# A change to a kernel

A Trainium2 kernel in raw Bass. Each change is traced through the code before it is run; then its result is given, and at the end why.

## The inputs

From the reference program:

~~~python
D_MODEL = 1024
BATCH = 1
SEQ = 1024
DEPTH = 1
GDN_HEADS = 4
GDN_DK = 128
GDN_DV = 128
GDN_CONV = 4
GDN_CHUNK = 64
HG_HEADS = 4
HG_DF = 128
HG_DI = 128
HG_CHUNK = 16
N_BRANCH = 2
NORM_EPS = 1e-6
GDN_QK = GDN_HEADS * GDN_DK
GDN_V = GDN_HEADS * GDN_DV
HG_F = HG_HEADS * HG_DF
HG_I = HG_HEADS * HG_DI
SPLIT_SIZES = [2 * GDN_QK + GDN_V,
               GDN_HEADS,
               GDN_HEADS,
               GDN_V,
               HG_F,
               HG_F,
               HG_I,
               HG_I,
               N_BRANCH * D_MODEL]
IN_COLS = sum(SPLIT_SIZES)
SPLIT_IDX = [int(v) for v in np.cumsum(SPLIT_SIZES)[:-1]]
kernel_name = "hybrid_gdn_hgrn2_gated_merge"
_drawn_inputs = setup_inputs
def setup_inputs(seed: int = 0) -> dict:
    key = jax.random.key(seed)
    ks = jax.random.split(key, 12)
    f32 = jnp.float32
    x = jax.random.normal(ks[0], (BATCH, SEQ, D_MODEL), f32)
    norm_w = 1.0 + 0.02 * jax.random.normal(ks[1], (DEPTH, D_MODEL), f32)
    w_in = jax.random.normal(ks[2], (DEPTH, D_MODEL, IN_COLS), f32) * D_MODEL ** -0.5
    conv_w = jax.random.normal(ks[3], (DEPTH, GDN_CONV, 2 * GDN_QK + GDN_V), f32) * GDN_CONV ** -0.5
    a_log = jnp.log(jax.random.uniform(ks[4], (DEPTH, GDN_HEADS), f32, 1.0, 16.0))
    dt = jnp.exp(jax.random.uniform(ks[5], (DEPTH, GDN_HEADS), f32, np.log(1e-3), np.log(1e-1)))
    dt_bias = dt + jnp.log(-jnp.expm1(-dt))
    gdn_norm_w = 1.0 + 0.02 * jax.random.normal(ks[6], (DEPTH, GDN_DV), f32)
    hg_lb_logits = 0.1 * jax.random.normal(ks[7], (DEPTH, HG_F), f32)
    hg_norm_w = 1.0 + 0.02 * jax.random.normal(ks[8], (DEPTH, HG_DI), f32)
    w_branch = jax.random.normal(ks[9], (DEPTH, N_BRANCH, GDN_V, D_MODEL), f32) * GDN_V ** -0.5
    w_out = jax.random.normal(ks[10], (DEPTH, D_MODEL, D_MODEL), f32) * D_MODEL ** -0.5
    final_norm_w = 1.0 + 0.02 * jax.random.normal(ks[11], (D_MODEL,), f32)
    return {"x": x, "norm_w": norm_w, "w_in": w_in, "conv_w": conv_w, "a_log": a_log,
            "dt_bias": dt_bias, "gdn_norm_w": gdn_norm_w, "hg_lb_logits": hg_lb_logits,
            "hg_norm_w": hg_norm_w, "w_branch": w_branch, "w_out": w_out,
            "final_norm_w": final_norm_w}
def setup_inputs(seed=0):
    import zlib
    import numpy as np
    out = dict(_drawn_inputs(seed))
    spreads = {}
    factors = {'norm_w': 3.095, 'gdn_norm_w': 8.0, 'hg_norm_w': 8.0, 'final_norm_w': 2.827}
    for name, (base, spread) in spreads.items():
        noise = np.random.default_rng([zlib.crc32(name.encode()), seed]).standard_normal(out[name].shape)
        drawn = base * np.exp(spread * noise) if base else spread * noise
        out[name] = __import__('jax').numpy.asarray(drawn.astype(out[name].dtype))
    for name, factor in factors.items():
        out[name] = (out[name] * factor).astype(out[name].dtype)
    return out
~~~

## The kernel

This version passes the check below. Parts that the changes do not touch are left out, as marked.

~~~python
from contextlib import ExitStack
import concourse.bass as bass
from concourse import mybir
F32 = mybir.dt.float32
F32R = mybir.dt.float32r
I32 = mybir.dt.int32
ALU = mybir.AluOpType
ACT = mybir.ActivationFunctionType
P = 128
TOK = 1024
DM = 1024
NT = TOK // P
KS = DM // P
H = 4
HALF = 512
EPS = 1e-6
LV = 7
QSCALE = float(P) ** -0.5
MM = 3 * KS
S_AB, S_QKV, S_HQF, S_HI, S_ZA, S_ZB, S_MERGE = 0, 1, 13, 21, 25, 29, 33
S_OUT = S_MERGE + 3 * KS
NS = S_OUT + KS
RING = 3
def first_group(s):
    if s < S_MERGE:
        return 2 * s
    d, r = divmod(s - S_MERGE, 3)
    return 2 * S_MERGE + 8 * d + 2 * r
def end_group(s):
    return first_group(s + 1)
ALL_GROUPS = first_group(S_OUT)
def bass_hybrid_gdn_hgrn2(nc, xT, xtok, w_tiles, params, fnorm, consts, out):
    with ExitStack() as ctx:
        def place(name, shape, dt, offset):
            return nc.alloc_sbuf_tensor_at(name, shape, dt, offset=offset)
        def stack(top):
            def sb(name, shape, dt=F32):
                size = 4
                for n in shape[1:]:
                    size *= n
                t = place(name, shape, dt, top[0])
                top[0] += (size + 31) // 32 * 32
                return t
            return sb
        def sem(name):
            return ctx.enter_context(nc.semaphore(name))
        top = [(nc.sbuf_base + 31) // 32 * 32]
        sb = stack(top)
        xhi = sb("xhi", [P, KS, TOK], F32R)
        xlo = sb("xlo", [P, KS, TOK], F32R)
        ring0 = top[0]
        whi = [sb(f"whi{i}", [P, KS, P], F32R) for i in range(RING)]
        wlo = [sb(f"wlo{i}", [P, KS, P], F32R) for i in range(RING)]
        wraw = [sb(f"wraw{i}", [P, KS, P]) for i in range(2)]
        rms0 = top[0]
        rms = sb("rms", [P, TOK])
        cst = sb("cst", [P, 3 * P + (2 * LV - 1) * 64])
        ones = sb("ones", [P, P])
# ... lines 59 to 61 left out
        ident, tri, pair_mask = cst[:, 0:P], cst[:, P:2 * P], cst[:, 2 * P:3 * P]
# ... lines 63 to 67 left out
        eps, one = col[:, 0:1], col[:, 1:2]
        nega = col[0:H, 2:3]
        lb, omlb, lbe = col[:, 4:8], col[:, 8:12], col[:, 16:20]
        gcs, gle, kdc = col[:, 12:16], col[:, 16:20], col[:, 20:24]
        ssh, rh = col[:, 24:40].rearrange("p (t e) -> p t e", e=2), col[:, 40:48]
        arena = top[0]
        SLOT = 3 * HALF * 4
        X = place("X", [P, 9, 3 * HALF], F32, arena)
        xraw = place("xraw", [P, KS, TOK], F32, arena)
        work = arena + 56 * 1024
        w1 = [work]
        sb = stack(w1)
        pre = sb("pre", [P, 3 + TOK])
        conv = [sb(f"conv{i}", [P, HALF]) for i in range(2)]
        sqx = [sb(f"sqx{i}", [P, TOK]) for i in range(2)]
        ab = sb("ab", [64, TOK])
        ab1 = sb("ab1", [H, TOK])
        ab2 = sb("ab2", [H, TOK])
        gb = sb("gb", [64, TOK])
        w2 = [work]
        sb = stack(w2)
        sq = sb("sq", [P, 2, HALF])
# ... lines 90 to 93 left out
        AT = sb("AT", [P, H, P])
        QK = sb("QK", [P, H, P])
        T = sb("T", [P, H, P])
        TT = sb("TT", [P, H, P])
        X0 = sb("X0", [P, HALF])
        vnew = sb("vnew", [P, H, P])
        S = sb("S", [P, H, P])
        U = [sb(f"U{i}", [P, H, P]) for i in range(1, LV)]
        w3 = [work]
        sb = stack(w3)
# ... lines 104 to 107 left out
        sb = stack(w3b)
        QP = [sb(f"QP{i}", [P, H, P]) for i in range(2)]
        KR = [sb(f"KR{i}", [P, H, P]) for i in range(2)]
        FF = [sb(f"FF{i}", [P, H, P]) for i in range(2)]
        TOT = sb("TOT", [P, H * P])
        HA = sb("HA", [P, H, P])
        kdt = sb("kdt", [P, H, P])
        HS = sb("HS", [P, H, P])
# ... lines 116 to 122 left out
        gateb = place("gateb", [P, TOK], F32, work + 40960)
        wohi = place("wohi", [P, KS, DM], F32R, work)
        wolo = place("wolo", [P, KS, DM], F32R, arena + 4 * SLOT)
        hat = [ring0 + 4096 * t for t in range(6)] + [rms0, work + 40960]
        hres = [place(f"hres{t}", [P, DM], F32, hat[t]) for t in range(NT)]
        scr = place("scr", [P, DM], F32, arena)
        fnw = place("fnw", [P, DM], F32, arena + 4096)
        assert max(w1[0], w2[0], w3b[0], work + 45056) <= nc.sbuf_usable_end
        B = [ctx.enter_context(nc.psum_tensor(f"bank{i}", [P, HALF], F32)) for i in range(8)]
        s_prm, s_cst, s_fn = sem("s_prm"), sem("s_cst"), sem("s_fn")
        s_x = [sem(f"x_landed{k}") for k in range(KS)]
        s_w = [sem("w_landed0"), sem("w_landed1")]
        s_res = [sem(f"res_landed{t}") for t in range(NT)]
        x_sq, x_hi, x_lo = sem("x_sq"), sem("x_hi"), sem("x_lo")
        ss_done, rms_done = sem("ss_done"), sem("rms_done")
        w_hi, w_lo = sem("w_hi"), sem("w_lo")
        acc_done = sem("acc_done")
# ... lines 140 to 143 left out
        tap_done, conv_done, silu_done = sem("tap_done"), sem("conv_done"), sem("silu_done")
        ab_row, ab_act, gb_row, gb_turned = sem("ab_row"), sem("ab_act"), sem("gb_row"), sem("gb_turned")
        sq_done, ssq_done, rs_done, qk_norm = sem("sq_done"), sem("ssq_done"), sem("rs_done"), sem("qk_norm")
        gcum_done, dif_done, kv_turned, att_done = (
            sem("gcum_done"), sem("dif_done"), sem("kv_turned"), sem("att_done"))
        dec_done, egr_done, kdc_done, v_out = sem("dec_done"), sem("egr_done"), sem("kdc_done"), sem("v_out")
        decm_done, kg_done = sem("decm_done"), sem("kg_done")
        tt_first, tt_turned, t_first = sem("tt_first"), sem("tt_turned"), sem("t_first")
        qk_ready, u_psum, u_ready, t_psum, t_ready = (
            sem("qk_ready"), sem("u_psum"), sem("u_ready"), sem("t_psum"), sem("t_ready"))
        kd_ready = sem("kd_ready")
        ks_done, x0_done, tx_done, vn_done = sem("ks_done"), sem("x0_done"), sem("tx_done"), sem("vn_done")
        o_done, su_done, s_ready, oa_out = sem("o_done"), sem("su_done"), sem("s_ready"), sem("oa_out")
        hi_turned, hi_out = sem("hi_turned"), sem("hi_out")
# ... lines 158 to 169 left out
        def rows(t):
            return slice(P * t, P * (t + 1))
        def qkv(t):
            return X[:, t + 1, :].rearrange("p (c n) -> p c n", n=P)
        def blocks(ap, s):
            return ap.rearrange("p h (b e s) -> p (h b) e s", e=2, s=s)
        def packed(ap, s):
            return ap.rearrange("p (b s) -> p b s", s=s)
        def even_odd(ap, s):
            return ap.rearrange("p h (b e s) -> p h b e s", e=2, s=s)
        def mask(m, s):
            return m.rearrange("p (b s) -> p b s", s=s)[:, None, :, :].broadcast_to([P, 2, 64 // s, s])
        def pair(g):
            return slice(2 * g, 2 * g + 2)
        def by_head(ap):
            return ap[:, :, None].broadcast_to([P, H, P])
        def totals(lv, t, g=None):
            if lv == 0:
                tot = FF[t % 2][:].rearrange("p h n -> p (h n)")
            else:
                at = sum(H * P >> i for i in range(1, lv))
                tot = TOT[:, at:at + (H * P >> lv)]
            if g is not None:
                n = 2 * P >> lv
                tot = tot[:, n * g:n * (g + 1)]
            return tot.rearrange("p (b e) -> p b e", e=2)
        def level(t, lv, g):
            return (t * (LV - 1) + lv - 1) * 2 + g + 1
        def hlevel(t, lv, g):
            return (t * LV + lv) * 2 + g + 1
        def out_of_bank(eng, g):
            eng.wait_ge(acc_out[g % 2], g // 2 + 1)
        def leave(eng):
            eng.drain().then_inc(phase, 1)
        def enter(eng, n):
            eng.wait_ge(phase, 4 * n)
        block = ctx.enter_context(nc.Block())
        @block.sync
        def _(sp):
            def load_w(s):
                if s >= 2:
                    sp.wait_ge(w_hi, s - 1)
                    sp.wait_ge(w_lo, s - 1)
                sp.dma_start(wraw[s % 2][:].rearrange("p k n -> p (k n)"), w_tiles[s]).then_inc(s_w[s % 2], 16)
            sp.dma_start(prm[:], params).then_inc(s_prm, 16)
            sp.dma_start(xraw[:, 0, :], xT[0:P, :]).then_inc(s_x[0], 16)
            load_w(0)
            for k in range(1, KS):
                sp.dma_start(xraw[:, k, :], xT[P * k:P * (k + 1), :]).then_inc(s_x[k], 16)
                if k == 4:
                    load_w(1)
            sp.dma_start(cst[:], consts).then_inc(s_cst, 16)
            for s in range(2, NS):
                load_w(s)
            sp.wait_ge(acc_done, ALL_GROUPS)
            sp.wait_ge(m_done, 2 * KS)
            for t in range(NT):
                sp.dma_start(hres[t][:], xtok[rows(t), :]).then_inc(s_res[t], 16)
            sp.wait_ge(m_hi, KS)
            sp.wait_ge(m_lo, KS)
            sp.dma_start(fnw[:], fnorm).then_inc(s_fn, 16)
            for t in range(NT):
                sp.wait_ge(h_out, t + 1)
                sp.dma_start(out[rows(t), :], hres[t][:]).then_inc(stored, 16)
            sp.wait_ge(stored, 16 * NT)
        @block.tensor
        def _(pe):
            def gemm(s, n0=0, n1=2 * MM):
                for n in range(n0, n1):
                    half, m = divmod(n, MM)
                    k, term = divmod(m, 3)
                    g = first_group(s) + half
                    if n == 0:
                        pe.wait_ge(w_hi, s + 1)
                        pe.wait_ge(w_lo, s + 1)
                    if m == 0:
                        pe.wait_ge(acc_out[g % 2], g // 2)
                    w = wlo if term == 2 else whi
                    x = xlo if term == 1 else xhi
                    mm = nc.tensor.matmul(B[g % 2][:], w[s % RING][:, k, :], x[:, k, HALF * half:HALF * (half + 1)],
                                          start=(m == 0), stop=(m == MM - 1))
                    if m == MM - 1:
                        mm.then_inc(acc_done, 1)
            def square_sums(src, banks):
                for i, b in enumerate(banks):
                    mm = nc.tensor.matmul(B[b][:], ones[:], src[:, i, :], start=True, stop=True)
                return mm
# ... lines 257 to 259 left out
            for k in range(KS):
                pe.wait_ge(x_hi, k + 1)
                pe.wait_ge(x_lo, k + 1)
                for half in range(2):
                    part = slice(HALF * half, HALF * (half + 1))
                    for term in range(3):
                        w = wlo if term == 2 else whi
                        x = xlo if term == 1 else xhi
                        mm = nc.tensor.matmul(B[half][:], w[0][:, k, :], x[:, k, part],
                                              start=(k == 0 and term == 0), stop=(k == KS - 1 and term == 2))
                    if k == KS - 1:
                        mm.then_inc(acc_done, 1)
                pe.wait_ge(x_sq, k + 1)
                for half in range(2):
                    part = slice(HALF * half, HALF * (half + 1))
                    nc.tensor.matmul(B[2 + half][:], ones[:], sqx[k % 2][:, part],
                                     start=(k == 0), stop=(k == KS - 1)).then_inc(ss_done, 1)
            for s in range(S_QKV, S_HQF):
                for half in range(2):
                    gemm(s, MM * half, MM * (half + 1))
                if s == 4:
# ... lines 281 to 288 left out
            def fill(t, n, upto=2 * MM):
                n = min(n, upto - fed[t])
                gemm(S_HQF + t, fed[t], fed[t] + n)
                fed[t] += n
            def norm_sums(t):
                pe.wait_ge(sq_done, t + 1)
                if t:
                    pe.wait_ge(kd_ready, t)
                    pe.wait_ge(v_out, t)
                nc.tensor.matmul(B[2][:], ones[:], sq[:, 0, :], start=True, stop=True)
                nc.tensor.matmul(B[4][:], ones[:], sq[:, 1, :], start=True, stop=True).then_inc(ssq_done, 1)
            def decay_sums(t):
                if t:
                    pe.wait_ge(s_ready, t)
                if t >= 2:
                    pe.wait_ge(oa_out, t - 1)
                nc.tensor.matmul(B[3][:, 0:H], tri, gb_col[:, t, 0, :], start=True, stop=True)
                for h in range(H):
                    mm = nc.tensor.matmul(B[5][:, P * h:P * (h + 1)],
                                          gb_col[:, t, 0, h:h + 1].broadcast_to([P, P]), tri, start=True, stop=True)
                mm.then_inc(gcum_done, 1)
            def new_values(t):
                pe.wait_ge(x0_done, t + 1)
                pe.wait_ge(t_ready, level(t, LV - 1, 1))
                for h in range(H):
                    mm = nc.tensor.matmul(B[3][:, P * h:P * (h + 1)], TT[:, h, :], X0[:, P * h:P * (h + 1)],
                                          start=True, stop=True)
                mm.then_inc(tx_done, 1)
# ... lines 317 to 335 left out
            for t in range(NT):
# ... lines 337 to 361 left out
                for lv in range(1, LV):
                    s = 1 << lv
                    for g in range(2):
                        if lv == 1:
                            pe.wait_ge(t_first, t + 1)
                        else:
                            pe.wait_ge(t_ready, level(t, lv - 1, g))
                        for i in range(2):
                            h = 2 * g + i
                            mm = nc.tensor.matmul(packed(B[6 + g][:, 64 * i:64 * (i + 1)], s), AT[:, h, :],
                                                  blocks(T[:, h:h + 1, :], s)[:, :, 0, :], start=True, stop=True)
                        mm.then_inc(u_psum, 1)
                        fill(t, 1, upto)
                    for g in range(2):
                        pe.wait_ge(u_ready, level(t, lv, g))
                        for i in range(2 if lv < LV - 1 else 0):
                            h = 2 * g + i
                            nc.tensor.matmul(packed(B[6 + g][:, 128 + 64 * i:128 + 64 * (i + 1)], s), TT[:, h, :],
                                             blocks(U[lv - 1][:, h:h + 1, :], s)[:, :, 0, :], start=True, stop=True)
                        for i in range(2):
                            h = 2 * g + i
                            mm = nc.tensor.matmul(packed(B[6 + g][:, 256 + 64 * i:256 + 64 * (i + 1)], s),
                                                  U[lv - 1][:, h, :], blocks(TT[:, h:h + 1, :], s)[:, :, 1, :],
                                                  start=True, stop=True)
                        mm.then_inc(t_psum, 1)
                        fill(t, 2, upto)
                    if lv == 1 and not last:
# ... lines 389 to 434 left out
                def fill(n):
                    n = min(n, MM * (t % 2 + 1) - fed[0])
                    gemm(S_ZA + t // 2, fed[0], fed[0] + n)
                    fed[0] += n
# ... lines 439 to 511 left out
                                                      stop=(h == H - 1 and term == 2))
                        mm.then_inc(acc_done, 1)
            def out_product(t, k, e, last):
                part = slice(HALF * e, HALF * (e + 1))
                for term in range(3):
                    m = xlo if term == 1 else xhi
                    w = wolo if term == 2 else wohi
                    mm = nc.tensor.matmul(B[t][:], m[:, k, P * t:P * (t + 1)], w[:, k, part],
                                          start=(k == 0 and term == 0), stop=(k == KS - 1 and term == 2))
                if last:
                    mm.then_inc(out_done, 1)
            pe.wait_ge(acc_out[0], ALL_GROUPS // 2)
            pe.wait_ge(acc_out[1], ALL_GROUPS // 2)
            for k in range(KS):
                pe.wait_ge(m_hi, k + 1)
                pe.wait_ge(m_lo, k + 1)
                pe.wait_ge(w_hi, S_OUT + k + 1)
                pe.wait_ge(w_lo, S_OUT + k + 1)
                for t in range(NT):
                    out_product(t, k, 0, k == KS - 1)
            for t in range(NT):
                pe.wait_ge(h_res, t + 1)
                for k in range(KS):
                    out_product(t, k, 1, k == KS - 1)
        def split_target(s):
            if s < S_OUT:
                return whi[s % RING][:], wlo[s % RING][:]
            k = s - S_OUT
            cut = "p (k n) -> p k n"
            return wohi[:, k, :].rearrange(cut, k=KS), wolo[:, k, :].rearrange(cut, k=KS)
        def split_waits(eng, s):
            eng.wait_ge(s_w[s % 2], 16 * (s // 2 + 1))
            if s >= S_OUT:
                eng.wait_ge(acc_done, ALL_GROUPS)
            elif s >= RING:
                eng.wait_ge(acc_done, end_group(s - RING))
        @block.scalar
        def _(act):
            def link(ins, n=[0]):
                n[0] += 1
                ins.then_inc(astep, 1)
                act.wait_ge(astep, n[0])
            def split_hi(s):
                split_waits(act, s)
                nc.scalar.activation(split_target(s)[0], wraw[s % 2][:], ACT.Identity).then_inc(w_hi, 1)
# ... lines 557 to 560 left out
            for k in range(KS):
                act.wait_ge(s_x[k], 16)
                nc.scalar.activation(xhi[:, k, :], xraw[:, k, :], ACT.Identity, scale=nw[:, k:k + 1]).then_inc(x_hi, 1)
                if k >= 2:
                    act.wait_ge(ss_done, 2 * (k - 1))
                nc.scalar.activation(sqx[k % 2][:], xraw[:, k, :], ACT.Square).then_inc(x_sq, 1)
            split_hi(1)
            act.wait_ge(ss_done, 2 * KS)
            for half in range(2):
                part = rms[:, HALF * half:HALF * (half + 1)]
                link(nc.scalar.activation(part, B[2 + half][:], ACT.Ln, bias=eps, scale=1.0 / DM))
                nc.scalar.activation(part, part, ACT.Exp, scale=-0.5).then_inc(rms_done, 1)
            nc.scalar.activation(nega, alog, ACT.Exp).then_inc(ab_act, 1)
            act.wait_ge(ab_row, 1)
            nc.scalar.activation(lbe, lbe, ACT.Exp).then_inc(ab_act, 1)
            act.wait_ge(ab_row, 2)
            link(nc.scalar.activation(ab2[:], ab2[:], ACT.Exp))
            nc.scalar.activation(ab2[:], ab2[:], ACT.Ln, bias=one[0:H]).then_inc(ab_act, 1)
            nc.scalar.activation(ab[32:32 + H, :], ab[32:32 + H, :], ACT.Exp, scale=-1.0).then_inc(ab_act, 1)
            split_hi(2)
            def silu(u):
                s, half = S_QKV + u // 2, u % 2
                act.wait_ge(conv_done, u + 1)
                c = s - S_QKV
                dst = X[:, 4 * half + 1:4 * half + 5, P * c:P * (c + 1)]
                nc.scalar.activation(dst, conv[half][:].rearrange("p (t n) -> p t n", n=P),
                                     ACT.Silu).then_inc(silu_done, 1)
# ... lines 588 to 599 left out
            leave(act)
            enter(act, 1)
            nc.scalar.preload_act_table_set("natural_log_exp_and_others")
            def norms(t):
                if t:
                    act.wait_ge(qk_norm, t)
                nc.scalar.activation(sq[:].rearrange("p g n -> p (g n)"), X[:, t + 1, 0:2 * HALF],
                                     ACT.Square).then_inc(sq_done, 1)
                act.wait_ge(ssq_done, t + 1)
                for i, b in ((0, 2), (1, 4)):
                    link(nc.scalar.activation(sq[:, i, :], B[b][:], ACT.Ln, bias=eps))
                    nc.scalar.activation(sq[:, i, :], sq[:, i, :], ACT.Exp, scale=-0.5).then_inc(rs_done, 1)
            def decays(t):
                act.wait_ge(dif_done, t + 1)
                nc.scalar.activation(dec[t % 2][:], dec[t % 2][:], ACT.Exp).then_inc(dec_done, 1)
                nc.scalar.activation(egr[t % 2][:].rearrange("p h n -> p (h n)"), B[5][:], ACT.Exp).then_inc(egr_done, 1)
                nc.scalar.activation(kdc, gle, ACT.Exp).then_inc(kdc_done, 1)
            norms(0)
            decays(0)
            for t in range(NT + 1):
                if t < NT:
                    act.wait_ge(kv_turned, t + 1)
                    nc.scalar.activation(vtok[:], B[4][:], ACT.Identity).then_inc(v_out, 1)
                if t:
                    act.wait_ge(o_done, t)
                    nc.scalar.activation(X[:, t - 1, 2 * HALF:3 * HALF], B[5][:], ACT.Identity).then_inc(oa_out, 1)
                if t < NT:
                    act.wait_ge(tt_turned, t + 1)
                    nc.scalar.activation(T[:].rearrange("p h n -> p (h n)"), B[6][:], ACT.Identity).then_inc(t_first, 1)
                if t < NT - 1:
                    norms(t + 1)
                if t < NT:
                    split_hi(S_HQF + t + 2)
                if t < NT - 1:
                    decays(t + 1)
            leave(act)
            enter(act, 2)
            def out_squares(u, src):
                if u:
                    act.wait_ge(o_nrm, u)
                nc.scalar.activation(nrm[:].rearrange("p (a b) -> p a b", b=P), src, ACT.Square).then_inc(o_sq, 1)
                act.wait_ge(o_ss, u + 1)
                link(nc.scalar.activation(nrm[:], B[3][:], ACT.Ln, bias=eps, scale=1.0 / P))
                nc.scalar.activation(nrm[:], nrm[:], ACT.Exp, scale=-0.5).then_inc(o_rs, 1)
            def hi_copy(u):
                act.wait_ge(hi_turned, u + 1)
                c, half = divmod(u, 2)
                nc.scalar.activation(hitok[:, 4 * half:4 * half + 4, c, :],
                                     B[2][:].rearrange("p (t n) -> p t n", n=P), ACT.Identity).then_inc(hi_out, 1)
# ... lines 649 to 657 left out
            def z_gate(u):
                out_of_bank(act, 2 * S_ZA + u)
                nc.scalar.activation(sg[u % 2][:], zr[u % 2][:], ACT.Sigmoid).then_inc(z_sig, 1)
            def forget(t):
                tile = X[:, 4:8, P * t:P * (t + 1)]
                if t >= 2:
                    act.wait_ge(hk_turned, t - 1)
                nc.scalar.activation(KR[t % 2][:], tile, ACT.Sigmoid, scale=-1.0).then_inc(hf_sig, 1)
                nc.scalar.activation(FF[t % 2][:], tile, ACT.Sigmoid).then_inc(hf_sig, 1)
# ... lines 667 to 722 left out
            def split_lo(s):
                split_waits(pool, s)
                pool.wait_ge(w_hi, s + 1)
                hi, lo = split_target(s)
                nc.gpsimd.tensor_tensor(lo, wraw[s % 2][:], hi.bitcast(F32), ALU.subtract).then_inc(w_lo, 1)
# ... lines 728 to 737 left out
            def mask_decays(t):
                pool.wait_ge(dec_done, t + 1)
                nc.gpsimd.tensor_tensor(dec[t % 2][:], dec[t % 2][:], tri[:, None, :].broadcast_to([P, H, P]),
                                        ALU.mult).then_inc(decm_done, 1)
# ... lines 742 to 774 left out
            def complement(t):
                pool.wait_ge(hf_sig, 2 * t + 1)
                nc.gpsimd.tensor_tensor(KR[t % 2][:], KR[t % 2][:], by_head(omlb), ALU.mult).then_inc(hk_lb, 1)
# ... lines 778 to 808 left out
        def _(dve):
            V = nc.vector
            steps = [0]
            def link(ins):
                steps[0] += 1
                ins.then_inc(dstep, 1)
                dve.wait_ge(dstep, steps[0])
            def take(g, dst, rows_=P):
                dve.wait_ge(acc_done, g + 1)
                half = g % 2
                r = rms[0:rows_, HALF * half:HALF * (half + 1)]
                b = B[half][0:rows_, :]
                if len(dst.shape) == 3:
                    r, b = (a.rearrange("p (t n) -> p t n", n=P) for a in (r, b))
                V.tensor_tensor(dst, b, r, ALU.mult).then_inc(acc_out[half], 1)
            dve.wait_ge(s_prm, 16)
            V.memset(pre[:, 0:3], 0.0)
            link(V.memset(gb[:], 0.0))
            V.tensor_tensor(lbe, lbl, lbl, ALU.subtract).then_inc(ab_row, 1)
            for k in range(KS):
                dve.wait_ge(x_hi, k + 1)
                V.scalar_tensor_tensor(out=xlo[:, k, :], in0=xraw[:, k, :], scalar=nw[:, k:k + 1],
                                       in1=xhi[:, k, :].bitcast(F32), op0=ALU.mult,
                                       op1=ALU.subtract).then_inc(x_lo, 1)
            dve.wait_ge(rms_done, 2)
            take(0, ab[:, 0:HALF], 64)
            take(1, ab[:, HALF:TOK], 64)
            def decays(n):
                if n == 0:
                    dve.wait_ge(acc_out[0], 1)
                    dve.wait_ge(acc_out[1], 1)
                    V.tensor_scalar(ab1[:], ab[0:H, :], dtb, 0.0, ALU.add, ALU.max)
                    link(V.tensor_scalar(ab2[:], ab[0:H, :], dtb, None, ALU.add))
                    link(V.tensor_scalar(gb[0:H, :], ab2[:], -1.0, None, ALU.mult))
                    V.tensor_tensor(ab2[:], ab2[:], gb[0:H, :], ALU.min).then_inc(ab_row, 1)
                elif n == 1:
                    dve.wait_ge(ab_act, 1)
                    link(V.tensor_scalar(nega, nega, -1.0, None, ALU.mult))
                    dve.wait_ge(ab_act, 3)
                    link(V.tensor_tensor(ab1[:], ab1[:], ab2[:], ALU.add))
                    V.tensor_scalar(gb[0:H, :], ab1[:], nega, None, ALU.mult).then_inc(gb_row, 1)
                elif n == 2:
                    dve.wait_ge(ab_act, 4)
                    link(V.tensor_scalar(ab[32:32 + H, :], ab[32:32 + H, :], 1.0, None, ALU.add))
                    V.reciprocal(gb[32:32 + H, :], ab[32:32 + H, :]).then_inc(gb_row, 1)
                elif n == 3:
                    link(V.reciprocal(lb, lbe))
                    link(V.tensor_tensor(lbe, lbe, lb, ALU.mult))
                    link(V.tensor_tensor(lb, lbe, lbe, ALU.subtract))
                    V.tensor_scalar(omlb, lb, -1.0, 1.0, ALU.mult, ALU.add)
                elif n == 8:
                    dve.wait_ge(gb_turned, 1)
                    V.tensor_copy(gb_col[:], B[4][:].rearrange("p (t e n) -> p t e n", t=NT, n=32)[:, :, :, 0:H]
                                  ).then_inc(gb_turned, 1)
# ... lines 863 to 878 left out
            leave(dve)
            enter(dve, 1)
            def norm_q(t):
                dve.wait_ge(rs_done, 2 * t + 1)
                q = X[:, t + 1, 0:HALF]
                V.scalar_tensor_tensor(out=q, in0=q, scalar=QSCALE, in1=sq[:, 0, :], op0=ALU.mult, op1=ALU.mult)
            def norm_k(t):
                dve.wait_ge(rs_done, 2 * t + 2)
                k = X[:, t + 1, HALF:2 * HALF]
                V.tensor_tensor(k, k, sq[:, 1, :], ALU.mult).then_inc(qk_norm, 1)
            def differences(t, heads, last):
                dve.wait_ge(gcum_done, t + 1)
                if not last:
                    link(V.tensor_copy(gcs, B[3][:, 0:H]))
                for h in heads:
                    V.tensor_scalar(dec[t % 2][:, h, :], B[5][:, P * h:P * (h + 1)], gcs[:, h:h + 1], 0.0,
                                    ALU.subtract, ALU.min)
                if last:
                    V.tensor_tensor(gle, B[5][:].rearrange("p (h n) -> p h n", n=P)[:, :, P - 1], gcs,
                                    ALU.subtract).then_inc(dif_done, 1)
            def new_values(t):
                dve.wait_ge(tx_done, t + 1)
                V.tensor_tensor(vnew[:], B[3][:].rearrange("p (h n) -> p h n", n=P), by_head(gb_col[:, t, 1, :]),
                                ALU.mult).then_inc(vn_done, 1)
            def new_state(t):
                dve.wait_ge(su_done, t + 1)
                for h in range(H):
                    ins = V.scalar_tensor_tensor(out=S[:, h, :], in0=S[:, h, :], scalar=egr[t % 2][:, h, P - 1:P],
                                                 in1=B[3][:, P * h:P * (h + 1)], op0=ALU.mult, op1=ALU.add)
                ins.then_inc(s_ready, 1)
            norm_q(0)
            norm_k(0)
            differences(0, (0, 1), False)
            differences(0, (2, 3), True)
            for t in range(NT):
                if t:
                    new_values(t - 1)
                dve.wait_ge(att_done, t + 1)
                dve.wait_ge(decm_done, t + 1)
                for h in range(H):
# ... lines 919 to 938 left out
                for lv in range(1, LV):
# ... lines 940 to 945 left out
                    for g in range(2):
                        dve.wait_ge(t_psum, level(t, lv, g))
                        if lv < LV - 1:
                            even = blocks(T[:, pair(g), :], s)[:, :, 0, :]
                            V.tensor_tensor(even, packed(B[6 + g][:, 128:256], s), even, ALU.add)
                        odd = blocks(TT[:, pair(g), :], s)[:, :, 1, :]
                        V.tensor_tensor(odd, packed(B[6 + g][:, 256:384], s), odd, ALU.add).then_inc(t_ready, 1)
                    if t < NT - 1:
                        if lv == 2:
                            differences(t + 1, (0, 1), False)
                        if lv == 3:
                            differences(t + 1, (2, 3), True)
                            norm_q(t + 1)
                        if lv == 4:
                            norm_k(t + 1)
                    if lv == 4:
                        take(2 * (S_HQF + t), X[:, t, 0:HALF])
                    if lv == 5:
# ... lines 964 to 983 left out
            def take_z(u):
                if u >= 2:
                    dve.wait_ge(z_y, u - 1)
                take(2 * S_ZA + u, zr[u % 2][:])
# ... lines 988 to 1000 left out
            def new_hstate(t):
                dve.wait_ge(hs_done, t + 1)
                for h in range(H):
                    ins = V.scalar_tensor_tensor(out=HS[:, h, :], in0=HS[:, h, :], scalar=TOT[:, 504 + h:505 + h],
                                                 in1=B[7][:, P * h:P * (h + 1)], op0=ALU.mult, op1=ALU.add)
                ins.then_inc(hs_ready, 1)
# ... lines 1007 to 1054 left out
            def split_y(br, h):
                dve.wait_ge(y_hi, H * br + h + 1)
                if br:
                    y, cut = X[:, h, 0:TOK], "p n -> p n"
                    hi, lo = yhi[br][:, h, :], ylo[br][:, h, :]
                else:
                    y = X[:, 0:NT, 2 * HALF + P * h:2 * HALF + P * (h + 1)]
                    hi, lo = (a[:, h, :].rearrange("p (t n) -> p t n", n=P) for a in (yhi[br], ylo[br]))
                V.tensor_tensor(lo, y, hi.bitcast(F32), ALU.subtract).then_inc(y_lo, 1)
            def take_gate(d, r, half):
                take(first_group(S_MERGE + 3 * d + r) + half,
                     (gateb if r else merged[d])[:, HALF * half:HALF * (half + 1)])
# ... lines 1067 to 1117 left out
    for lv in range(LV):
# ... lines 1119 to 1127 left out
def kernel(**inputs):
# ... lines 1129 to 1141 left out
    def tiles(w):
        return list(w.reshape(w.shape[0] // P, P, w.shape[1] // P, P).transpose(2, 1, 0, 3))
# ... lines 1144 to 1159 left out
    aps = [nc.dram_tensor(n, v.shape, mybir.dt.from_np(v.dtype), kind="ExternalInput").ap()
           for n, v in arrays.items()]
    out = nc.dram_tensor("out", (TOK, DM), F32, kind="ExternalOutput").ap()
# ... lines 1163 to 1166 left out
~~~

## The check

Each version is built for the chip and then run in the instruction-level simulator with its race detector on. The run must end, and the outputs must be finite and agree with the reference within bounds. A version can fail by a data race, a semaphore race, a deadlock, NaN or inf, wrong values, a read of memory that it has not written, or a refusal by the build. The simulator fills memory that was never written with NaN and refuses most reads of bytes that still belong to an earlier tile.

## Change 1, to the kernel above

~~~diff
--- before.py
+++ after.py
@@ -80,6 +80,7 @@
         pre = sb("pre", [P, 3 + TOK])
         conv = [sb(f"conv{i}", [P, HALF]) for i in range(2)]
         sqx = [sb(f"sqx{i}", [P, TOK]) for i in range(2)]
+        sqa = sb("sqa", [P, TOK])
         ab = sb("ab", [64, TOK])
         ab1 = sb("ab1", [H, TOK])
         ab2 = sb("ab2", [H, TOK])
@@ -123,7 +124,7 @@
         gateb = place("gateb", [P, TOK], F32, work + 40960)
         wohi = place("wohi", [P, KS, DM], F32R, work)
         wolo = place("wolo", [P, KS, DM], F32R, arena + 4 * SLOT)
-        hat = [ring0 + 4096 * t for t in range(6)] + [rms0, work + 40960]
+        hat = [base + 4096 * k for base in (work, arena + 4 * SLOT) for k in range(RING)] + [rms0, work + 40960]
         hres = [place(f"hres{t}", [P, DM], F32, hat[t]) for t in range(NT)]
         scr = place("scr", [P, DM], F32, arena)
         fnw = place("fnw", [P, DM], F32, arena + 4096)
@@ -133,7 +134,7 @@
         s_x = [sem(f"x_landed{k}") for k in range(KS)]
         s_w = [sem("w_landed0"), sem("w_landed1")]
         s_res = [sem(f"res_landed{t}") for t in range(NT)]
-        x_sq, x_hi, x_lo = sem("x_sq"), sem("x_hi"), sem("x_lo")
+        x_sq, x_hi, x_lo, sq_added = sem("x_sq"), sem("x_hi"), sem("x_lo"), sem("sq_added")
         ss_done, rms_done = sem("ss_done"), sem("rms_done")
         w_hi, w_lo = sem("w_hi"), sem("w_lo")
         acc_done = sem("acc_done")
@@ -144,13 +145,14 @@
         tap_done, conv_done, silu_done = sem("tap_done"), sem("conv_done"), sem("silu_done")
         ab_row, ab_act, gb_row, gb_turned = sem("ab_row"), sem("ab_act"), sem("gb_row"), sem("gb_turned")
         sq_done, ssq_done, rs_done, qk_norm = sem("sq_done"), sem("ssq_done"), sem("rs_done"), sem("qk_norm")
-        gcum_done, dif_done, kv_turned, att_done = (
-            sem("gcum_done"), sem("dif_done"), sem("kv_turned"), sem("att_done"))
+        gcum_done, gcs_out, dif_done, kv_turned, att_done = (
+            sem("gcum_done"), sem("gcs_out"), sem("dif_done"), sem("kv_turned"), sem("att_done"))
         dec_done, egr_done, kdc_done, v_out = sem("dec_done"), sem("egr_done"), sem("kdc_done"), sem("v_out")
         decm_done, kg_done = sem("decm_done"), sem("kg_done")
         tt_first, tt_turned, t_first = sem("tt_first"), sem("tt_turned"), sem("t_first")
         qk_ready, u_psum, u_ready, t_psum, t_ready = (
             sem("qk_ready"), sem("u_psum"), sem("u_ready"), sem("t_psum"), sem("t_ready"))
+        tt_psum, tt_ready = sem("tt_psum"), sem("tt_ready")
         kd_ready = sem("kd_ready")
         ks_done, x0_done, tx_done, vn_done = sem("ks_done"), sem("x0_done"), sem("tx_done"), sem("vn_done")
         o_done, su_done, s_ready, oa_out = sem("o_done"), sem("su_done"), sem("s_ready"), sem("oa_out")
@@ -195,6 +197,8 @@
             return tot.rearrange("p (b e) -> p b e", e=2)
         def level(t, lv, g):
             return (t * (LV - 1) + lv - 1) * 2 + g + 1
+        def turned(t, lv, g):
+            return (t * (LV - 2) + lv - 1) * 2 + g + 1
         def hlevel(t, lv, g):
             return (t * LV + lv) * 2 + g + 1
         def out_of_bank(eng, g):
@@ -203,6 +207,11 @@
             eng.drain().then_inc(phase, 1)
         def enter(eng, n):
             eng.wait_ge(phase, 4 * n)
+        def wout(k):
+            if k < RING:
+                i = (S_OUT + k) % RING
+                return [w[i][:].rearrange("p k n -> p (k n)") for w in (whi, wlo)]
+            return wohi[:, k, :], wolo[:, k, :]
         block = ctx.enter_context(nc.Block())
         @block.sync
         def _(sp):
@@ -242,7 +251,7 @@
                     if n == 0:
                         pe.wait_ge(w_hi, s + 1)
                         pe.wait_ge(w_lo, s + 1)
-                    if m == 0:
+                    if m == 0 and s > S_QKV:
                         pe.wait_ge(acc_out[g % 2], g // 2)
                     w = wlo if term == 2 else whi
                     x = xlo if term == 1 else xhi
@@ -265,16 +274,17 @@
                     for term in range(3):
                         w = wlo if term == 2 else whi
                         x = xlo if term == 1 else xhi
-                        mm = nc.tensor.matmul(B[half][:], w[0][:, k, :], x[:, k, part],
+                        mm = nc.tensor.matmul(B[4 + half][:], w[0][:, k, :], x[:, k, part],
                                               start=(k == 0 and term == 0), stop=(k == KS - 1 and term == 2))
                     if k == KS - 1:
                         mm.then_inc(acc_done, 1)
-                pe.wait_ge(x_sq, k + 1)
-                for half in range(2):
-                    part = slice(HALF * half, HALF * (half + 1))
-                    nc.tensor.matmul(B[2 + half][:], ones[:], sqx[k % 2][:, part],
-                                     start=(k == 0), stop=(k == KS - 1)).then_inc(ss_done, 1)
-            for s in range(S_QKV, S_HQF):
+            gemm(S_QKV, 0, 12)
+            for half in range(2):
+                pe.wait_ge(sq_added, KS - 1 + half)
+                nc.tensor.matmul(B[2 + half][:], ones[:], sqa[:, HALF * half:HALF * (half + 1)],
+                                 start=True, stop=True).then_inc(ss_done, 1)
+            gemm(S_QKV, 12)
+            for s in range(S_QKV + 1, S_HQF):
                 for half in range(2):
                     gemm(s, MM * half, MM * (half + 1))
                 if s == 4:
@@ -295,8 +305,8 @@
                 if t:
                     pe.wait_ge(kd_ready, t)
                     pe.wait_ge(v_out, t)
-                nc.tensor.matmul(B[2][:], ones[:], sq[:, 0, :], start=True, stop=True)
                 nc.tensor.matmul(B[4][:], ones[:], sq[:, 1, :], start=True, stop=True).then_inc(ssq_done, 1)
+                nc.tensor.matmul(B[2][:], ones[:], sq[:, 0, :], start=True, stop=True).then_inc(ssq_done, 1)
             def decay_sums(t):
                 if t:
                     pe.wait_ge(s_ready, t)
@@ -371,18 +381,30 @@
                             mm = nc.tensor.matmul(packed(B[6 + g][:, 64 * i:64 * (i + 1)], s), AT[:, h, :],
                                                   blocks(T[:, h:h + 1, :], s)[:, :, 0, :], start=True, stop=True)
                         mm.then_inc(u_psum, 1)
+                        if lv > 1:
+                            if lv == 2 and g == 0:
+                                pe.wait_ge(s_ready, t + 1)
+                            if lv == 3 and g == 0 and not last:
+                                pe.wait_ge(gcs_out, t + 2)
+                            if lv == 2 and g == 1 and not last:
+                                pe.wait_ge(rs_done, 2 * t + 3)
+                            for i in range(2):
+                                mm = nc.tensor.transpose(B[3 + g][:, P * i:P * (i + 1)], T[:, 2 * g + i, :], ident)
+                            mm.then_inc(tt_psum, 1)
                         fill(t, 1, upto)
                     for g in range(2):
                         pe.wait_ge(u_ready, level(t, lv, g))
-                        for i in range(2 if lv < LV - 1 else 0):
-                            h = 2 * g + i
-                            nc.tensor.matmul(packed(B[6 + g][:, 128 + 64 * i:128 + 64 * (i + 1)], s), TT[:, h, :],
-                                             blocks(U[lv - 1][:, h:h + 1, :], s)[:, :, 0, :], start=True, stop=True)
+                        if lv > 1:
+                            pe.wait_ge(tt_ready, turned(t, lv - 1, g))
                         for i in range(2):
                             h = 2 * g + i
-                            mm = nc.tensor.matmul(packed(B[6 + g][:, 256 + 64 * i:256 + 64 * (i + 1)], s),
-                                                  U[lv - 1][:, h, :], blocks(TT[:, h:h + 1, :], s)[:, :, 1, :],
-                                                  start=True, stop=True)
+                            dst = packed(B[6 + g][:, 128 + 64 * i:128 + 64 * (i + 1)], s)
+                            if lv < LV - 1:
+                                mm = nc.tensor.matmul(dst, TT[:, h, :], blocks(U[lv - 1][:, h:h + 1, :], s)[:, :, 0, :],
+                                                      start=True, stop=True)
+                            else:
+                                mm = nc.tensor.matmul(dst, U[lv - 1][:, h, :], blocks(TT[:, h:h + 1, :], s)[:, :, 1, :],
+                                                      start=True, stop=True)
                         mm.then_inc(t_psum, 1)
                         fill(t, 2, upto)
                     if lv == 1 and not last:
@@ -512,11 +534,11 @@
                                                       stop=(h == H - 1 and term == 2))
                         mm.then_inc(acc_done, 1)
             def out_product(t, k, e, last):
-                part = slice(HALF * e, HALF * (e + 1))
+                hi, lo = wout(k)
                 for term in range(3):
                     m = xlo if term == 1 else xhi
-                    w = wolo if term == 2 else wohi
-                    mm = nc.tensor.matmul(B[t][:], m[:, k, P * t:P * (t + 1)], w[:, k, part],
+                    w = lo if term == 2 else hi
+                    mm = nc.tensor.matmul(B[t][:], m[:, k, P * t:P * (t + 1)], w[:, HALF * e:HALF * (e + 1)],
                                           start=(k == 0 and term == 0), stop=(k == KS - 1 and term == 2))
                 if last:
                     mm.then_inc(out_done, 1)
@@ -534,14 +556,14 @@
                 for k in range(KS):
                     out_product(t, k, 1, k == KS - 1)
         def split_target(s):
-            if s < S_OUT:
+            if s < S_OUT + RING:
                 return whi[s % RING][:], wlo[s % RING][:]
             k = s - S_OUT
             cut = "p (k n) -> p k n"
             return wohi[:, k, :].rearrange(cut, k=KS), wolo[:, k, :].rearrange(cut, k=KS)
         def split_waits(eng, s):
             eng.wait_ge(s_w[s % 2], 16 * (s // 2 + 1))
-            if s >= S_OUT:
+            if s >= S_OUT + RING:
                 eng.wait_ge(acc_done, ALL_GROUPS)
             elif s >= RING:
                 eng.wait_ge(acc_done, end_group(s - RING))
@@ -562,11 +584,11 @@
                 act.wait_ge(s_x[k], 16)
                 nc.scalar.activation(xhi[:, k, :], xraw[:, k, :], ACT.Identity, scale=nw[:, k:k + 1]).then_inc(x_hi, 1)
                 if k >= 2:
-                    act.wait_ge(ss_done, 2 * (k - 1))
+                    act.wait_ge(sq_added, k - 1)
                 nc.scalar.activation(sqx[k % 2][:], xraw[:, k, :], ACT.Square).then_inc(x_sq, 1)
             split_hi(1)
-            act.wait_ge(ss_done, 2 * KS)
             for half in range(2):
+                act.wait_ge(ss_done, half + 1)
                 part = rms[:, HALF * half:HALF * (half + 1)]
                 link(nc.scalar.activation(part, B[2 + half][:], ACT.Ln, bias=eps, scale=1.0 / DM))
                 nc.scalar.activation(part, part, ACT.Exp, scale=-0.5).then_inc(rms_done, 1)
@@ -600,21 +622,28 @@
             leave(act)
             enter(act, 1)
             nc.scalar.preload_act_table_set("natural_log_exp_and_others")
-            def norms(t):
+            def squares(t):
                 if t:
                     act.wait_ge(qk_norm, t)
                 nc.scalar.activation(sq[:].rearrange("p g n -> p (g n)"), X[:, t + 1, 0:2 * HALF],
                                      ACT.Square).then_inc(sq_done, 1)
-                act.wait_ge(ssq_done, t + 1)
-                for i, b in ((0, 2), (1, 4)):
-                    link(nc.scalar.activation(sq[:, i, :], B[b][:], ACT.Ln, bias=eps))
-                    nc.scalar.activation(sq[:, i, :], sq[:, i, :], ACT.Exp, scale=-0.5).then_inc(rs_done, 1)
+            def norm(t, i):
+                act.wait_ge(ssq_done, 2 * (t + 1) - i)
+                link(nc.scalar.activation(sq[:, i, :], B[2 + 2 * i][:], ACT.Ln, bias=eps))
+                nc.scalar.activation(sq[:, i, :], sq[:, i, :], ACT.Exp, scale=-0.5).then_inc(rs_done, 1)
+            def turned_t(t, lv):
+                for g in range(2):
+                    act.wait_ge(tt_psum, turned(t, lv, g))
+                    nc.scalar.activation(TT[:, pair(g), :].rearrange("p h n -> p (h n)"), B[3 + g][:, 0:256],
+                                         ACT.Identity).then_inc(tt_ready, 1)
             def decays(t):
                 act.wait_ge(dif_done, t + 1)
                 nc.scalar.activation(dec[t % 2][:], dec[t % 2][:], ACT.Exp).then_inc(dec_done, 1)
                 nc.scalar.activation(egr[t % 2][:].rearrange("p h n -> p (h n)"), B[5][:], ACT.Exp).then_inc(egr_done, 1)
                 nc.scalar.activation(kdc, gle, ACT.Exp).then_inc(kdc_done, 1)
-            norms(0)
+            squares(0)
+            norm(0, 1)
+            norm(0, 0)
             decays(0)
             for t in range(NT + 1):
                 if t < NT:
@@ -627,11 +656,17 @@
                     act.wait_ge(tt_turned, t + 1)
                     nc.scalar.activation(T[:].rearrange("p h n -> p (h n)"), B[6][:], ACT.Identity).then_inc(t_first, 1)
                 if t < NT - 1:
-                    norms(t + 1)
-                if t < NT:
-                    split_hi(S_HQF + t + 2)
-                if t < NT - 1:
-                    decays(t + 1)
+                    squares(t + 1)
+                for lv in range(1, LV - 1 if t < NT else 1):
+                    if lv == 1 and t < NT - 1:
+                        norm(t + 1, 1)
+                    turned_t(t, lv)
+                    if lv == 1 and t < NT - 1:
+                        norm(t + 1, 0)
+                    if lv == 3:
+                        split_hi(S_HQF + t + 2)
+                    if lv == 4 and t < NT - 1:
+                        decays(t + 1)
             leave(act)
             enter(act, 2)
             def out_squares(u, src):
@@ -817,7 +852,7 @@
                 dve.wait_ge(acc_done, g + 1)
                 half = g % 2
                 r = rms[0:rows_, HALF * half:HALF * (half + 1)]
-                b = B[half][0:rows_, :]
+                b = B[half + (4 if g < 2 else 0)][0:rows_, :]
                 if len(dst.shape) == 3:
                     r, b = (a.rearrange("p (t n) -> p t n", n=P) for a in (r, b))
                 V.tensor_tensor(dst, b, r, ALU.mult).then_inc(acc_out[half], 1)
@@ -830,6 +865,15 @@
                 V.scalar_tensor_tensor(out=xlo[:, k, :], in0=xraw[:, k, :], scalar=nw[:, k:k + 1],
                                        in1=xhi[:, k, :].bitcast(F32), op0=ALU.mult,
                                        op1=ALU.subtract).then_inc(x_lo, 1)
+                if k:
+                    dve.wait_ge(x_sq, k + 1)
+                    if k >= 2:
+                        dve.wait_ge(sq_added, k - 1)
+                    for half in range(2 if k == KS - 1 else 1):
+                        part = slice(HALF * half, HALF * (half + 1)) if k == KS - 1 else slice(0, TOK)
+                        before = sqa if k >= 2 else sqx[0]
+                        V.tensor_tensor(sqa[:, part], before[:, part], sqx[k % 2][:, part],
+                                        ALU.add).then_inc(sq_added, 1)
             dve.wait_ge(rms_done, 2)
             take(0, ab[:, 0:HALF], 64)
             take(1, ab[:, HALF:TOK], 64)
@@ -879,17 +923,19 @@
             leave(dve)
             enter(dve, 1)
             def norm_q(t):
+                dve.wait_ge(rs_done, 2 * t + 2)
+                q = X[:, t + 1, 0:HALF]
+                V.scalar_tensor_tensor(out=q, in0=q, scalar=QSCALE, in1=sq[:, 0, :], op0=ALU.mult,
+                                       op1=ALU.mult).then_inc(qk_norm, 1)
+            def norm_k(t):
                 dve.wait_ge(rs_done, 2 * t + 1)
-                q = X[:, t + 1, 0:HALF]
-                V.scalar_tensor_tensor(out=q, in0=q, scalar=QSCALE, in1=sq[:, 0, :], op0=ALU.mult, op1=ALU.mult)
-            def norm_k(t):
-                dve.wait_ge(rs_done, 2 * t + 2)
                 k = X[:, t + 1, HALF:2 * HALF]
-                V.tensor_tensor(k, k, sq[:, 1, :], ALU.mult).then_inc(qk_norm, 1)
+                V.tensor_tensor(k, k, sq[:, 1, :], ALU.mult)
             def differences(t, heads, last):
                 dve.wait_ge(gcum_done, t + 1)
                 if not last:
-                    link(V.tensor_copy(gcs, B[3][:, 0:H]))
+                    V.tensor_copy(gcs, B[3][:, 0:H]).then_inc(gcs_out, 1)
+                    dve.wait_ge(gcs_out, t + 1)
                 for h in heads:
                     V.tensor_scalar(dec[t % 2][:, h, :], B[5][:, P * h:P * (h + 1)], gcs[:, h:h + 1], 0.0,
                                     ALU.subtract, ALU.min)
@@ -906,8 +952,8 @@
                     ins = V.scalar_tensor_tensor(out=S[:, h, :], in0=S[:, h, :], scalar=egr[t % 2][:, h, P - 1:P],
                                                  in1=B[3][:, P * h:P * (h + 1)], op0=ALU.mult, op1=ALU.add)
                 ins.then_inc(s_ready, 1)
+            norm_k(0)
             norm_q(0)
-            norm_k(0)
             differences(0, (0, 1), False)
             differences(0, (2, 3), True)
             for t in range(NT):
@@ -946,18 +992,18 @@
                     for g in range(2):
                         dve.wait_ge(t_psum, level(t, lv, g))
                         if lv < LV - 1:
-                            even = blocks(T[:, pair(g), :], s)[:, :, 0, :]
-                            V.tensor_tensor(even, packed(B[6 + g][:, 128:256], s), even, ALU.add)
-                        odd = blocks(TT[:, pair(g), :], s)[:, :, 1, :]
-                        V.tensor_tensor(odd, packed(B[6 + g][:, 256:384], s), odd, ALU.add).then_inc(t_ready, 1)
+                            part = blocks(T[:, pair(g), :], s)[:, :, 0, :]
+                        else:
+                            part = blocks(TT[:, pair(g), :], s)[:, :, 1, :]
+                        V.tensor_tensor(part, packed(B[6 + g][:, 128:256], s), part, ALU.add).then_inc(t_ready, 1)
                     if t < NT - 1:
                         if lv == 2:
                             differences(t + 1, (0, 1), False)
                         if lv == 3:
                             differences(t + 1, (2, 3), True)
+                            norm_k(t + 1)
+                        if lv == 4:
                             norm_q(t + 1)
-                        if lv == 4:
-                            norm_k(t + 1)
                     if lv == 4:
                         take(2 * (S_HQF + t), X[:, t, 0:HALF])
                     if lv == 5:
~~~

### Trace

1. The hunks in order.
- `sqa` is added to the `w1` stack (4096 bytes a partition).
- `hat` moves `hres[0..5]` to the first three rows of `wohi` and of `wolo`.
- New semaphores: `sq_added`, `gcs_out`, `tt_psum`, `tt_ready`.
- New helpers `turned` and `wout`.
- `gemm` skips its bank wait for `s == S_QKV`.
- Slice 0 moves to banks 4 and 5; the sums of squares become two matmuls on `sqa`.
- `norm_sums` swaps its order and increments `ssq_done` twice.
- The level loop adds transposes of T into B[3+g], and drops one of two products.
- `out_product`, `split_target`, `split_waits` put output slices 0 to 2 into the ring.
- ACT: per-half `ss_done` wait, `norms` cut into `squares` and `norm`, new `turned_t`, `split_hi` and `decays` moved inside the levels.
- DVE: `take` bank, adds into `sqa`, q and k norms swapped, `gcs_out`, one add per level.

2. Space. `w1` becomes 4128 + 4096 + 8192 + 4096 + 4×4096 = 36896 bytes. The assert already carries `work + 45056`, so the maximum is unmoved by this stack.

3. `sqa` ordering. Increments of `sq_added`: one each at k = 1..6, two at k = 7, total 8. At k = 2 ACT waits for 1, and add 1 has then read `sqx[0]`. At k = 3 it waits for 2, while `sqx[1]` was last read by add 1. At k = 7 it waits for 6. Can it lock? Add 2 needs `x_sq` ≥ 3, which ACT gives before asking for `sq_added` ≥ 2. The add at k = 1 writes all of `sqa` from `sqx[0]` and `sqx[1]`, so no unwritten byte is read. From k = 2 DVE waits `sq_added` ≥ k-1, which closes its own read-after-write.

4. Sums on PE. `pe.wait_ge(sq_added, KS - 1 + half)` is 7, then 8: exactly the two half adds. `gemm(S_QKV, 0, 12)` precedes them and needs `w_hi` ≥ 2; `split_hi(1)` stands before ACT's first `ss_done` wait, so no cycle. ACT reads B[2] after `ss_done` 1 while PE may write B[3]: different banks.

5. Banks 4 and 5. Groups 0 and 1 write B[4], B[5], and `take` adds 4 for `g < 2`. Group 2 starts in B[0] with no wait; no earlier product is printed there. Group 4 waits `acc_out[0]` ≥ 2, meaning groups 0 and 2 are taken. The later turning of gb uses B[4]; it takes `gb`, which DVE writes after `decays(0)` waits `acc_out` ≥ 1. The PE wait itself is in omitted lines, but the data dependency is there.

6. q and k norms. At t, `ssq_done` is 2t+1 after B[4] and 2t+2 after B[2]. `norm(t, 1)` waits 2t+1 and reads B[4]; `norm(t, 0)` waits 2t+2 and reads B[2]. `rs_done` is 2t+1 for k and 2t+2 for q, matching `norm_k` and `norm_q`. `qk_norm` now sits on `norm_q`, which follows `norm_k` on DVE everywhere (level 3, then level 4; also before the loop). VectorE is a strict FIFO, so the k write precedes it.

7. Transpose counts. PE produces for lv = 2..6, ACT takes `turned_t` for 1..5: five levels of two, as `LV - 2` says. t = 0, lv 2, g 0 gives 1; `turned(0, 1, 0)` is 1. t = 0, lv 6, g 1 gives 10; `turned(0, 5, 1)` = 10. t = 7 ends at 80. PE's second loop waits the same value before reading TT.

8. Is TT the right value? At lv, PE waits `t_ready(lv-1, g)` before transposing `T[:, 2g+i]`, after DVE's even-block add. T gets updated for lv 1..5, and the level 6 transpose brings the level 5 result. At level 6 only TT's odd blocks are added, from columns 128:256, where PE now writes them. The old odd update was the mirror of the even one, so TT remains T transposed.

9. Write-after-read on TT and T. ACT overwrites TT(g) after `tt_psum`, whose matmuls follow every earlier read of TT(g) on PE; MATMULs complete in program order. DVE changes T(g) after `t_psum(lv, g)`, which follows the transposes of that level. Level 6's DVE read of TT follows `t_psum`, which follows PE's `tt_ready` wait.

10. B[3] at level 2, g = 0: `s_ready` ≥ t+1. Does that demand `new_state(t)`, a cycle? `decay_sums(t+1)` already waits the same value and must run during iteration t, as `differences(t + 1, ...)` consumes it there. So one initial increment has to exist, and t+1 means `new_state(t-1)` has read B[3]. At level 3 the wait `gcs_out` ≥ t+2 covers the copy of `gcs` for t+1; differences(0) gives 1, differences(t+1) gives t+2, issued after DVE's level 2 `t_ready`. This fits a decay sum issued between the two levels; its place is in omitted lines.

11. B[4] at level 2, g = 1: `rs_done` ≥ 2t+3 is `norm(t+1, 1)`, the reader of B[4]. ACT does it before `turned_t(t, 1)`, so no cycle. For t = 7 there is no such wait; the earlier reader is the `vtok` copy, which precedes the `t_first` copy on in-order ACT, and PE waits `t_first` at level 1. From level 3 each bank is freed by the `tt_ready` wait of the previous level. Any KS product in these banks during the levels lies in omitted lines.

12. ACT's new order in a middle trip, t = 3: `squares(4)`, `norm(4,1)`, `turned_t(3,1)`, `norm(4,0)`, `turned_t` 2 and 3, `split_hi(18)`, `turned_t(3,4)`, `decays(4)`, `turned_t(3,5)`. `norm_k(4)` at DVE level 3 needs `rs_done` 9, already given; `norm_q(4)` at level 4 needs 10, given after `turned_t(3,1)`. `dif_done` 5 comes at DVE level 3. `split_hi(18)` waits `end_group(15)` = 32, iteration 2's product; slice 18 is first used two iterations later. Every wait points backward. Pool's sequence around `split_lo` is omitted.

13. Output slices. S_OUT = 57, 57 % 3 = 0. Slice 57 waits `end_group(54)` = 124, slice 58 waits 126, slice 59 waits 130 = ALL_GROUPS. `wout(k)` indexes the same buffers; each flattens to [128, 1024], and a half is 512 columns of F32R. Slices k ≥ 3 keep `wohi`, `wolo`.

14. `hres[0..2]` cover `work` to +12288, rows 0..2 of `wohi`; `hres[3..5]` the same rows of `wolo`. Those rows have no writer or reader any more. The DMA waits `acc_done` ALL_GROUPS, the wait that guarded `wohi` and `wolo` before, plus `m_done`. Whether `merged` lies elsewhere is in omitted lines, but splits formerly wrote those rows behind the same `acc_done` wait.

15. Forecast. No printed line yields a fault; counts, banks and spaces agree. The riskiest new access is the transpose into B[3] and B[4] at levels 2 and 3, closed by the `s_ready`, `gcs_out`, `rs_done` and `tt_ready` waits. The remaining risk is an unordered bank write in the omitted PE lines, which would be a race, or an omitted order that makes a cycle. The version is expected to pass.

Verdict before the run: it passes the check (chance of passing: 75 in 100).

### Result

The version passed the check.

## Why change 1 passed

A near version failed with a data race:

~~~text
PsumBankConflict: PSUM bank conflict (core 0): DVE READ(bank6) and the earlier PE WRITE(bank6) both use PSUM bank 6, partitions 0-31, and nothing orders them: the earlier instruction is PE instruction #709 and engine DVE is only synchronized with PE instructions through #707.
Prior Instruction I-1172 :  PE Matmult out=[dt.float32@bank6_set+384:[[512, 128], [1, 128]]] in=[dt.float32@cst_60_set:[[1216, 128], [1, 128]], dt.float32@T_86_set+128:[[512, 128], [1, 128]]] start_tensor_calc=True stop_tensor_calc=True is_transpose=True tile_size=(128, 128) tile_position=(0, 0)  update:S[tt_psum]++1
[cut]
~~~

From that version to this one (the hunks that bear on the fault; 8 others are left out):

~~~diff
--- before.py
+++ after.py
@@ -383,7 +383,12 @@
                         mm.then_inc(u_psum, 1)
                         if lv > 1:
+                            if lv == 2 and g == 0:
+                                pe.wait_ge(s_ready, t + 1)
+                            if lv == 3 and g == 0 and not last:
+                                pe.wait_ge(gcs_out, t + 2)
+                            if lv == 2 and g == 1 and not last:
+                                pe.wait_ge(rs_done, 2 * t + 3)
                             for i in range(2):
-                                mm = nc.tensor.transpose(B[6 + g][:, 256 + P * i:256 + P * (i + 1)],
-                                                         T[:, 2 * g + i, :], ident)
+                                mm = nc.tensor.transpose(B[3 + g][:, P * i:P * (i + 1)], T[:, 2 * g + i, :], ident)
                             mm.then_inc(tt_psum, 1)
                         fill(t, 1, upto)
@@ -630,5 +635,5 @@
                 for g in range(2):
                     act.wait_ge(tt_psum, turned(t, lv, g))
-                    nc.scalar.activation(TT[:, pair(g), :].rearrange("p h n -> p (h n)"), B[6 + g][:, 256:512],
+                    nc.scalar.activation(TT[:, pair(g), :].rearrange("p h n -> p (h n)"), B[3 + g][:, 0:256],
                                          ACT.Identity).then_inc(tt_ready, 1)
             def decays(t):
~~~

The easiest place to break is the new transpose of T, issued on PE between `mm.then_inc(u_psum, 1)` and the second loop. In the near version it wrote `B[6 + g][:, 256 + P * i:...]`.

Its message names the transpose into bank 6 at +384 with T at +128, so g = 0, i = 1. DVE is synchronized only through PE #707; the transpose is #709. Likely #707 is the U product carrying `u_psum` and the DVE read is the copy into U, whose lines are left out. `u_psum` covers nothing issued after it. The columns differ, but by the message and the PSUM page two engines on one bank and quadrant must be ordered whatever the address.

In the passing version the transpose writes `B[3 + g]` and ACT reads it there. In the printed lines of the level loop bank 6+g then receives only the U product, and the second product after `pe.wait_ge(u_ready, level(t, lv, g))`. The next U product waits `t_ready`, which follows DVE's add.

The new banks have their own earlier readers. Those that are printed are closed by `pe.wait_ge(s_ready, t + 1)`, `pe.wait_ge(gcs_out, t + 2)` and `pe.wait_ge(rs_done, 2 * t + 3)`, in the last trip for bank 4 by the `t_first` wait, and from level to level by `tt_ready`. No run of a version with the transpose in `B[3 + g]` and without those waits is shown.

On a chip. No chip run of this version is shown, and a pass in the simulator leaves that open.

The trace in hindsight. The forecast was right. Steps 10 and 11 decided it: they name the earlier users of banks 3 and 4 and the wait that frees each. 

Step 10 inferred an initial `s_ready` increment and the place of the decay sums, both of which stand in left-out lines. Step 11 left open a product in these banks, step 12 Pool's order, step 14 where `merged` lies. The pass settles these for the simulator's run: no race and no deadlock was reported. The trace did not ask whether DVE's bank 6 reads are ordered with what follows `u_psum`, the near version's fault.

To carry over. When a PE write is inserted after a matmul that carries a semaphore, check whether a waiter on that semaphore uses the same PSUM bank, whatever the columns. If the write goes to another bank, list that bank's earlier readers and the wait that frees each.
